# A change to a kernel

A Trainium2 kernel in raw Bass. Each change is traced through the code before it is run; then its result is given, and at the end why.

## The inputs

From the reference program:

~~~python
D_MODEL = 2048
BATCH = 1
SEQ = 256
DEPTH = 1
MIX_WIDTH = D_MODEL
FOURIER_WIDTH = MIX_WIDTH // 2
N_FOURIER_GROUPS = 4
FOURIER_GROUP_DIM = FOURIER_WIDTH // N_FOURIER_GROUPS
ATTN_WIDTH = MIX_WIDTH - FOURIER_WIDTH
HEAD_DIM = 128
N_HEADS = ATTN_WIDTH // HEAD_DIM
WINDOW_DILATIONS = ((128, 1), (512, 4), (2048, 16))
D_FF = 4 * D_MODEL
IN_WIDTH = FOURIER_WIDTH + 3 * ATTN_WIDTH
RMS_EPS = 1e-6
CTX_LEN = 256
GRID_W = 64
N_DIR = 2
MIX_WIDTH_2 = D_MODEL
GLA_HEADS = 4
GLA_WIDTH = MIX_WIDTH_2 // 2
GLA_DV = GLA_WIDTH // GLA_HEADS
GLA_DK = GLA_DV // 2
GLA_LR = 16
GLA_NORMALIZER = 16.0
MLSTM_HEADS = 4
MLSTM_WIDTH = MIX_WIDTH_2 - GLA_WIDTH
MLSTM_DV = MLSTM_WIDTH // MLSTM_HEADS
MLSTM_DK = MLSTM_DV // 2
CHUNK = 64
D_FF_2 = 128 * ((8 * D_MODEL // 3 + 127) // 128)
CONV_K = 3
EPS = 1e-6
PROJ_WIDTH = sum(PROJ_SIZES)
PROJ_SPLITS = tuple(int(s) for s in np.cumsum(PROJ_SIZES)[:-1])
_drawn_inputs = setup_inputs
def setup_inputs(seed=0):
    out = dict(first_inputs(seed))
    for name, value in second_inputs(seed + 1).items():
        if name != "x":
            out[name + "_2"] = value
    return out
def setup_inputs(seed=0):
    import zlib
    import numpy as np
    out = dict(_drawn_inputs(seed))
    spreads = {}
    factors = {'norm_mix_g': 3.703,
     'b_mod_2': 2.698,
     'gla_g_norm_2': 3.257,
     'mlstm_g_norm_2': 4.619,
     'conv_b_2': 23.508,
     'norm_mlp_g': 3.173,
     'g_norm2_2': 3.252}
    for name, (base, spread) in spreads.items():
        noise = np.random.default_rng([zlib.crc32(name.encode()), seed]).standard_normal(out[name].shape)
        drawn = base * np.exp(spread * noise) if base else spread * noise
        out[name] = __import__('jax').numpy.asarray(drawn.astype(out[name].dtype))
    for name, factor in factors.items():
        out[name] = (out[name] * factor).astype(out[name].dtype)
    return out
~~~

## The kernel

This version passes the check below. Parts that the changes do not touch are left out, as marked.

~~~python
import numpy as np
import concourse.bass as bass
from concourse import mybir
from contextlib import ExitStack
F32 = mybir.dt.float32
F32R = mybir.dt.float32r
U8 = mybir.dt.uint8
ALU = mybir.AluOpType
ACT = mybir.ActivationFunctionType
AX = mybir.AxisListType
P = 128
TOK = 256
# ... lines 13 to 24 left out
LR = 16
# ... lines 26 to 47 left out
CONST_A = [("ident", P), ("flip", P), ("suf", P), ("pre", P), ("inc_f", P), ("inc_b", P), ("one16", P),
# ... lines 49 to 56 left out
OFF_A, NA = offsets(CONST_A)
# ... lines 58 to 160 left out
def program(nc, t_in, gates_out, out):
# ... lines 162 to 164 left out
    with ctx:
# ... lines 166 to 193 left out
        K = 1024
# ... lines 195 to 197 left out
        def z_at(name, shape, dt, off, in_u=False):
            size = int(np.prod(shape[1:])) * 4
            if in_u:
                assert off + size <= 32 * K
                return at(name, shape, dt, u0 + off)
            assert Z + off + size <= 229344 - 640, (name, Z + off + size - 229344)
            return at(name, shape, dt, Z + off)
# ... lines 205 to 227 left out
        mod_slots3 = [z_at(f"mod_slot3{n}", [P, D], F32, (24 + 8 * n) * K) for n in range(2)]
        mod_slots2 = [z_at(f"mod_slot2{n}", [P, D], F32, (32 + 8 * n) * K) for n in range(2)]
        diag1 = z_at("diag1", [P, TC, P], F32, 45 * K)
        hg = z_at("hg", [P, TC, D], F32, 0, True)
        gfin1 = z_at("gfin1", [P, D], F32, 52 * K)
        gfin = z_at("gfin", [P, D], F32, 40 * K)
        junk1 = z_at("junk1", [P, 512], F32, 70 * K)
        junk2 = z_at("junk2", [P, 512], F32, 80 * K)
        junk = z_at("junk", [P, D], F32, 72 * K)
        xc = z_at("xc", [P, TC, D], F32, 32 * K)
        zc = z_at("zc", [P, TC, 4, 512], F32, 0)
        mvc = z_at("mvc", [P, TC, H, DV + 2], F32, 16 * K)
        zl = z_at("zl", [P, 10, TC, 512], F32, 0)[:, :, :, :].rearrange("p n t c -> p t n c")
        mv = z_at("mv", [P, TC, H, DV + 2], F32, 40 * K)
        LA = z_at("LA", [P, 2064], F32, 48 * K + 64)
        WK = z_at("WK", [P, 4, 512], F32, 24 * K + 64)
        KE = z_at("KE", [P, 4, 512], F32, 32 * K + 64)
        S0 = z_at("S0", [P, 2, H, DV], F32, 57 * K)
        CN = z_at("CN", [P, 2, H, 258], F32, 65 * K)
        wsr = z_at("wsr", [P, KD, 32], F32, 70 * K)
        wsh = z_at("wsh", [P, KD, 32], F32R, 74 * K)
        wsl = z_at("wsl", [P, KD, 32], F32R, 76 * K)
# ... lines 250 to 256 stand in the diff
        sm = z_at("sm", [P, TC, 32], F32, small)
        gm = z_at("gm", [P, TC, 2, 2, 8], F32, small + 256)
        wcol = z_at("wcol", [P, 2, TC, 8], F32, small + 512)
        ebend = z_at("ebend", [P, 2, H], F32, small + 640)
        mctx = z_at("mctx", [8, 4], F32, small + 704)
        kte = z_at("kte", [P, 512], F32, small + 768)
        gcol = z_at("gcol", [P, 2, 2, TC, 8], F32, small + 768 + 2048)
        hden = z_at("hden", [P, 2, TC, 4], F32, small + 1024 + 2048)
        rst = z_at("rst", [P, 4, TC, 8], F32, small + 768)
        bT = z_at("bT", [P, 2, H, TOK], F32, 0, True)
        gqT = z_at("gqT", [P, H, TOK], F32, 8 * K, True)
        gkT = z_at("gkT", [P, H, TOK], F32, 12 * K, True)
        XX = z_at("XX", [P, 2, H, TOK], F32, 16 * K, True)
        ST = z_at("ST", [P, H, TC, P], F32, 24 * K, True)
        EE = z_at("EE", [P, H, TOK], F32, 28 * K, True)
        EEs = [EE[:, :, :], zl[:, :, 0, :]]
        S1 = [z_at("S1a", [P, H, DV], F32, 0, True), z_at("S1b", [P, H, DV], F32, 52 * K)]
        kte1 = z_at("kte1", [P, 512], F32, 50 * K)
        rows = z_at("rows", [8, 11, TOK], F32, 20 * K, True)
        qI = at("qI", [P, 3, TOK], F32, whi0)
        WW = at("WW", [P, 3, 3, P], F32, whi0 + 3 * K)
        identr = at("identr", [P, P], F32R, whi0 + 3 * K + 4608)
# ... lines 279 to 291 left out
        PSA = ctx.enter_context(nc.psum_tensor("PSA", [P, 8, 512], F32))
# ... lines 293 to 304 left out
        ld = {n: sem("ld_" + n) for n in ("ident", "x0", "x1", "const", "vec", "cb", "lev", "wf", "xc", "ws", "wlr", "gf", "bl", "gh", "c", "gs", "gt", "out")}
# ... lines 306 to 318 left out
        blk2 = {n: sem(n) for n in (
            "ws_split", "nar_ready", "nar_done", "glr_ready", "glr_done", "dec_ready", "dec_done",
# ... lines 321 to 325 left out
            "w_act", "qi_done", "ms_ready", "sw_done", "mo_ready", "den_done", "mo_out", "mo_add", "ss_done", "rs_var", "rs_std", "ws_low",
            "y_done", "fin_done", "fin_act", "inv_done")}
        B = blk2
        ident = ca[:, OFF_A["ident"][0]:OFF_A["ident"][0] + P]
# ... lines 330 to 384 left out
        def _(sp):
            def load(dst, src, name):
                sp.dma_start(dst, src).then_inc(ld[name], 16)
# ... lines 388 to 446 left out
            load(ca[:, 0:P], t_in["const_a"][:, 0:P], "ident")
# ... lines 448 to 450 left out
            def store_gate(x, first):
                sp.dma_start(gates_out[x].rearrange("(k p) -> p k", p=P), modT[:, first:first + KD, 0], allow_slow_non_contiguous=True).then_inc(ld["gs"], 16)
            def load_gate(x):
                sp.wait_ge(ld["gs"], 16 * (x + 1))
                load(gtb[:, :], gates_out[x].partition_broadcast(P), "gt")
            def extra(p):
# ... lines 457 to 473 left out
                if p.name == "inC":
# ... lines 475 to 477 left out
                    load(wlr[:, :, :], t_in["w_lr"], "wlr")
# ... lines 479 to 494 left out
            for n, (t, c) in enumerate(LAST):
                sp.wait_ge(B["fin_done"] if n % 2 else B["fin_act"], n // 2 + 1)
                sp.dma_start(out[t * P:(t + 1) * P, c * 1024:(c + 1) * 1024], h[:, t, c * 1024:(c + 1) * 1024]).then_inc(ld["out"], 16)
            sp.wait_ge(ld["out"], 16 * len(LAST))
        @block.tensor
        def _(pe):
# ... lines 501 to 514 left out
                mm.then_inc(tile_used, 1)
            def mod_columns(bank, g, apart=False):
                pe.wait_ge(row_done, g + 1)
                if apart:
                    pe.wait_ge(mini_done, g)
                for c in range(2):
                    mm = pe.matmul(PSA[:, bank, UW + 2 * c:UW + 2 * c + 2], modrow[:, c * P:(c + 1) * P], cA("sel"), start=True, stop=True)
                mm.then_inc(mini_ready, 1)
            def fill_tiles(f, u, bank):
                for t in range(UNIT):
                    q = f.seq0 + UNIT * u + t
                    mod_tile(bank, q % SLOTS, 16 * (q // SLOTS + 1), t)
            def narrow(x, part):
                if part == 0:
                    pe.wait_ge(B["ws_low"], 1)
                    pe.wait_ge(u_ready, 24 + 8 * x)
                    for k in range(KD):
                        mm = product(PSA[0:32, 4, 0:TOK], wsh[:, k, :], wsl[:, k, :], uhi[:, k, :], ulo[:, k, :], k == 0, k == KD - 1)
                    mm.then_inc(B["nar_ready"], 1)
                elif part == 1:
                    pe.wait_ge(B["glr_done"], x + 1)
                    for t in range(TC):
                        mm = pe.transpose(PSA[:, 5, t * 32:(t + 1) * 32], glrT[:, t * P:(t + 1) * P], ident[0:32, 0:32])
# ... lines 538 to 547 stand in the diff
            def stream(p, u0=None, a0=None, between={}):
                def body(i, part):
                    first = isinstance(i, int) and i == 0
                    for b in range(p.blocks):
                        nblk = p.blk0 + b + i * p.blocks
                        b0 = p.bank(b)
                        new = first and b == 0
                        for t in range(p.per_block):
                            if t == 0 and not (isinstance(nblk, int) and nblk < 2):
                                pe.wait_ge(acc_free, nblk - 1)
                            if new and u0 is not None:
                                if p.kind == "tok":
                                    pe.wait_ge(u_ready, u0 + t + 1)
                            if new and a0 is not None:
                                per = 4 if p.name.startswith("dn1") else 2
                                pe.wait_ge(a_ready, a0 + (min(2 * t + 2, p.k) + per - 1) // per)
                            wh, wl = weights(p, i, b, t)
                            if p.kind == "tok":
                                xh, xl = (ahi, alo) if p.name.startswith("dn") else (uhi, ulo)
                                for kk in range(2):
                                    k = 2 * t + kk
                                    if k >= p.k:
                                        continue
# ... lines 571 to 596 left out
            def transposes(j, ns):
                banks = tp_banks(j)
                for n in ns:
# ... lines 600 to 611 left out
                    for kk in range(2):
                        for t in range(TC):
# ... lines 614 to 621 left out
                            if j in (0, 1, 4):
                                mm = pe.transpose(dst, src, ident)
# ... lines 624 to 629 left out
            pe.wait_ge(ld["ident"], 16)
            for t in range(TC):
                pe.wait_ge(ld[f"x{t}"], 16)
            transposes(0, range(4))
            stream(BY["in1"], u0=0, between=rest_of_transposes(BY["in1"], 0))
            pe.wait_ge(ld["const"], 16)
            pe.wait_ge(ld["cb"], 32)
            pe.wait_ge(ld["wf"], 16)
            pe.wait_ge(acc_free, BY["out1"].blk0)
            for s in range(NH + 3):
# ... lines 640 to 671 left out
                if s < NH:
                    if s >= 1:
                        pe.wait_ge(qk_done, s)
                    for n, c0 in enumerate((1024, 2048)):
                        for t in range(TC):
                            mm = pe.transpose(PSA[:, 4, n * TOK + t * P:n * TOK + (t + 1) * P], z1[:, t, c0 + s * DH:c0 + (s + 1) * DH], ident)
# ... lines 678 to 688 left out
                if 0 <= hd < NH:
# ... lines 690 to 692 left out
                    for kc in range(TC):
                        for t in range(TC):
                            mm = pe.transpose(PSA[:, 6, kc * TOK + t * P:kc * TOK + (t + 1) * P], lg[:, hd % 2, t, kc * P:(kc + 1) * P], ident)
# ... lines 696 to 718 left out
            def gate_matrix_rows(x, bank):
                pe.wait_ge(B["gm_done"], x + 1)
                for kind in range(2):
                    for t in range(TC):
                        dst = PSA[0:8, bank, kind * TOK + t * P:kind * TOK + (t + 1) * P]
                        pe.matmul(dst, gm[:, t, 0, kind, :], ident, start=True, stop=False)
# ... lines 725 to 745 left out
            for z in range(2):
                for t in range(TC):
                    mm = pe.transpose(PSA[:, 7, (2 * z + t) * 8:(2 * z + t + 1) * 8], rows[:, 5 + z, t * P:(t + 1) * P], ident[0:8, 0:8])
# ... lines 749 to 777 left out
            def transposed(blk, b0, done):
                for hd in range(H):
                    for t in range(TC):
                        mm = pe.transpose(PSA[:, b0 + hd // 2, (hd % 2) * TOK + t * P:(hd % 2) * TOK + (t + 1) * P],
                                          zl[:, t, blk, hd * DK:(hd + 1) * DK], ident)
# ... lines 783 to 808 left out
            for m in range(2 * LEVELS):
# ... lines 810 to 832 left out
                if m == 7:
                    pe.wait_ge(B["mr_rev"], 2)
                    pe.wait_ge(B["mt_dve"], 1)
                    for w in range(2):
                        for z in range(2):
                            for t in range(TC):
                                c = ((w * 2 + z) * TC + t) * 8
                                mm = pe.transpose(PSA[:, 0, c:c + 8], rows2[:, (5 if w == 0 else 7) + z, t * P:(t + 1) * P], ident[0:8, 0:8])
# ... lines 841 to 847 left out
            def weights_of_head(hd):
                for z in range(2):
                    e = 4 * z + hd
                    pe.matmul(PSA[:, z, 0:384], selr[0:40, e:e + 1].broadcast_to([40, P]), hl[0:40, z, 2 * z:2 * z + 3, :], start=True, stop=False)
                    diag = PSA[:, z, 0:TOK] if z else PSA[:, z, P:3 * P]
                    pe.matmul(diag, identr[:, :], maskr[z][:, :].unsqueeze(1).broadcast_to([P, 2, P]), start=False, stop=True).then_inc(B["arg_ready"], 1)
                for z in range(2):
                    e = 4 * z + hd
                    inter = hl[0:40, z, 0:2, :] if z else hl[0:40, z, 3:5, :]
                    mm = pe.matmul(PSA[:, 5, z * TOK:(z + 1) * TOK], selr[0:40, e:e + 1].broadcast_to([40, P]), inter, start=True, stop=True)
# ... lines 858 to 917 left out
        def _(act):
# ... lines 919 to 928 left out
            def evacuate(p, i, b):
# ... lines 930 to 932 left out
                if p.evac in ("z1", "zc", "zl"):
                    act.wait_ge(tile_used, end)
                    z = {"z1": z1[:, :, :].rearrange("p t (n c) -> p t n c", c=512), "zc": zc, "zl": zl}[p.evac]
                    if p.evac == "z1":
                        if not isinstance(nb, int) or nb == 0:
                            act.wait_ge(diag_done, 2)
                        for t in range(TC):
                            ins = AF(z[:, t, nb, :], PSA[:, b0 + t, :], ACT.Copy, scale=stat[:, 0, 2 + t:3 + t])
                        ins.then_inc(acc_free, 1)
                        return
                    if p.evac == "zl" and nb >= 10:
                        for t in range(TC):
                            ins = AF(mv[:, t, 2 * nb - 20:2 * nb - 18, 0:DV], PSA[:, b0 + t, :].rearrange("p (e d) -> p e d", e=2), ACT.Copy)
                        ins.then_inc(acc_free, 1)
                        return
                    if p.evac == "zc" and nb >= 4:
                        for t in range(TC):
                            ins = AF(mvc[:, t, 2 * nb - 8:2 * nb - 6, 0:DV], PSA[:, b0 + t, :].rearrange("p (e d) -> p e d", e=2), ACT.Copy)
                        ins.then_inc(acc_free, 1)
                        return
                    func = ACT.Copy if p.evac != "zl" or nb // 2 not in (1, 2) else ACT.Silu if nb // 2 == 1 else ACT.Sigmoid
# ... lines 954 to 960 left out
                if p.kind == "feat":
# ... lines 962 to 968 left out
                    AF(low, PSA[:, b0:b0 + p.main // 2, TOK:2 * TOK], ACT.Copy).then_inc(low_copied, 1)
                if p.evac == "up1":
# ... lines 971 to 976 left out
                    AF(ahi[:, :, :].rearrange("p (n f) t -> p n (f t)", f=4)[:, nb, :], sq[:, :], ACT.Copy).then_inc(a_hi, 1)
# ... lines 978 to 982 left out
            def gated_high(p, i, b):
                nb = i * p.blocks + b
                w = 2 if p.main == 8 else 1
                act.wait_ge(sv_done, nb + 1 + A0[p.name])
                if w == 2:
                    dst = ahi[:, :, :].rearrange("p (n f) t -> p n f t", f=2)[:, nb + p.dest // 2, :, :]
                else:
                    dst = ahi[:, p.dest:p.dest + 1, :]
                AF(dst, sv[:, 0:w, :], ACT.Copy).then_inc(a_hi, 1)
            def parts(p):
                return {0: evacuate, 3: gate_silu, 4: gated_high} if p.evac == "up2" else {0: evacuate}
            def at_once(p):
                for piece in parts(p).values():
                    piece(p, p.iters - 1, p.blocks - 1)
            def split(p, i, b, t):
                n = p.main_at(b, t)
                w = TW
                if p.k == 11 and t == p.per_block - 1:
                    w = NBLK
                act.wait_ge(arrived[n % SLOTS], p.plus_tiles(16 * (n // SLOTS + 1), i, 2))
                AF(whi[:, n % SLOTS, 0:w], raw[:, n % SLOTS, 0:w], ACT.Copy).then_inc(hi_done, 1)
            def mod_rows(bank, g, used):
                act.wait_ge(tile_used, used)
                if not isinstance(g, int) or g:
                    act.wait_ge(mini_ready, g)
# ... lines 1008 to 1014 stand in the diff
                    ch.link(AF(TM[:, :], LA[:, :], ACT.Abs))
                elif part == 1:
                    ch.link(AF(TM[:, :], TM[:, :], ACT.Exp, scale=-1.0))
                else:
                    AF(TM[:, :], TM[:, :], ACT.Ln, bias=1.0).then_inc(B["abs_done"], 1)
            def silu_rows():
                act.wait_ge(ld["c"], 32)
                AF(c_all[:, :], c_all[:, :], ACT.Silu)
                AF(cc_all[:, :], cc_all[:, :], ACT.Silu).then_inc(c_silu, 1)
            def c_silu_again():
                act.wait_ge(ld["c"], 48)
                AF(c_all2[:, :], c_all2[:, :], ACT.Silu).then_inc(c_silu, 1)
            def mods_all_used():
                act.wait_ge(mod_used, BY["out2"].mod0)
            def stream(p, first, between={}, early=0, rest={}):
                def body(i, part):
                    for b in range(p.blocks):
                        for t in range(p.per_block):
                            if isinstance(i, int) and i == 0 and b == 0 and t == 0 and -1 in first:
                                first[-1]()
                            if not (isinstance(i, int) and i == 0 and b == 0 and t < early):
                                split(p, i, b, t)
# ... lines 1037 to 1066 left out
            def deviation(s):
# ... lines 1068 to 1071 left out
                AF(stat[:, s, 2:4], stat[:, s, 0:2], ACT.Sqrt, scale=1.0 / D, bias=cst[:, 63:64]).then_inc(stdd, 1)
            def sum_squares(s, src):
                for t in range(TC):
                    if src is h:
                        act.wait_ge(ld[f"x{t}"], 16)
# ... lines 1077 to 1080 left out
            def transposes_hi(j, A, Bc, ns=range(8)):
                banks = tp_banks(j)
                for n in ns:
                    act.wait_ge(tp_ready, 8 * j + n + 1)
                    if A is None:
                        ins = AF(uhi[:, 2 * n:2 * n + 2, :], PSA[:, banks[n], :], ACT.Copy)
                    else:
                        for kk in range(2):
                            k = 2 * n + kk
                            ins = AF(uhi[:, k, :], PSA[:, banks[n], kk * TOK:(kk + 1) * TOK], ACT.Identity,
                                     scale=A[:, k:k + 1], bias=Bc[:, k:k + 1] if Bc is not None else 0.0)
# ... lines 1092 to 1094 left out
            def start():
                act.wait_ge(ld["vec"], 16)
                AF(cst[:, 0:2 * KD].rearrange("p (k w) -> p w k", w=2),
                   vec[:, OFF_V["c"][0]:OFF_V["c"][0] + 2 * KD].rearrange("p (w k) -> p w k", w=2), ACT.Silu).then_inc(silu_done, 1)
            def mix1():
                for s in range(NH + 3):
                    g = s // 2
                    if s % 2 == 0 and g < NG:
# ... lines 1103 to 1105 left out
                        AF(AB[:, g % 2, 0, :], PSA[:, 0, 0:TOK], ACT.Copy).then_inc(fa_act, 1)
                    if s % 2 == 1 and g < NG:
# ... lines 1108 to 1111 left out
                        AF(nv[:, :, :], halves[:, :, EVEN:TOK], ACT.Copy)
                        AF(re[:, :, 0:EVEN:P], halves[:, :, 0:EVEN:P], ACT.Copy).then_inc(fb_act, 1)
                    g = s // 2 - 1
                    if s % 2 == 0 and 0 <= g < NG:
                        act.wait_ge(fc_ready, g + 1)
                        AF(uhi[:, 2 * g:2 * g + 2, :], PSA[:, 3, :], ACT.Copy).then_inc(fc_hi, 1)
                    if s < NH:
# ... lines 1119 to 1121 left out
                        AF(qk[:, s % 2, :], PSA[:, 4, :], ACT.Copy).then_inc(qk_done, 1)
# ... lines 1123 to 1129 left out
                    if 0 <= hd < NH:
# ... lines 1131 to 1133 left out
                        AF(pT[:, hd % 2, :, :], PSA[:, 6, :], ACT.Copy).then_inc(pt_done, 1)
                    hd = s - 3
                    if 0 <= hd < NH:
                        act.wait_ge(o_ready, hd + 1)
                        AF(uhi[:, 8 + hd, :], PSA[:, 7, 0:TOK], ACT.Copy).then_inc(o_hi, 1)
# ... lines 1139 to 1145 left out
            def narrow_split():
                act.wait_ge(ld["ws"], 16)
                AF(wsh[:, :, :], wsr[:, :, :], ACT.Copy).then_inc(B["ws_split"], 1)
            def context_states():
# ... lines 1150 to 1154 left out
                for n in range(4):
                    act.wait_ge(B["st_ready"], n + 1)
                    AF(S0[:, n // 2, 2 * (n % 2):2 * (n % 2) + 2, :], PSA[:, n, :], ACT.Copy).then_inc(B["st_done"], 1)
                for n in range(8):
                    act.wait_ge(B["cn_ready"], n + 1)
                    AF(CN[:, n // 4, n % 4, :], PSA[:, 4 + n % 2, 0:DV + 2], ACT.Copy).then_inc(B["cn_done"], 1)
            def heads2():
                heads = BY["heads"]
                def decays(m):
# ... lines 1164 to 1168 left out
                    AF(k_, k_, ACT.Exp, scale=-1.0).then_inc(B["e_exp"], 1)
# ... lines 1170 to 1183 left out
                def masks():
                    AF(hl[:, :, :, :].rearrange("p z h c -> p (z h c)"), ident[0:40, 0:1].broadcast_to([40, 10 * P]), ACT.Copy, scale=0.0).then_inc(B["hl_zero"], 1)
                    AF(identr[:, :], ident, ACT.Copy)
                    AF(selr[0:32, :], ident[0:32, 0:8], ACT.Copy)
                    AF(selr[32:64, :], ident[32:64, 32:40], ACT.Copy)
                    for z in range(2):
                        ins = AF(maskr[z][:, :], cA("inc_b" if z else "inc_f"), ACT.Copy, scale=-16.0 * NEG, bias=NEG)
                    ins.then_inc(B["mask_done"], 1)
                def row_highs():
                    act.wait_ge(B["mr_exp"], 2)
                    act.wait_ge(B["hl_zero"], 1)
                    AF(hl[0:8, 0, 1:5, :].rearrange("p (r h) c -> p r (h c)", h=2), rows2[:, 9:11, :], ACT.Copy)
                    AF(hl[0:8, 0, 0, :], rows2[:, 9, P:TOK], ACT.Copy).then_inc(B["hl_hi"], 1)
                    AF(hl[0:8, 1, 0:2, :].rearrange("p h c -> p (h c)"), rows2[:, 10, ::-1], ACT.Copy)
                    AF(hl[0:8, 1, 2:4, :].rearrange("p h c -> p (h c)"), rows2[:, 9, ::-1], ACT.Copy)
                    AF(hl[0:8, 1, 4, :], rows2[:, 9, TOK - 1:P - 1:-1], ACT.Copy).then_inc(B["hl_hi"], 1)
# ... lines 1200 to 1210 left out
                def forward_output(hd):
                    act.wait_ge(B["den_done"], hd + 1)
                    for jc in range(TC):
                        ins = AF(zl[:, jc, (1 if hd < 2 else 7), (hd % 2) * DV:(hd % 2 + 1) * DV], PSA[:, 2 + jc, 0:DV], ACT.Copy, scale=hden[:, 0, jc, 1:2])
# ... lines 1215 to 1220 left out
                AF(bT[:, 0, :, :], PSA[:, 6:8, :], ACT.Copy).then_inc(B["cum_done"], 1)
                act.wait_ge(B["gqt_ready"], 1)
                AF(gqT[:, :, :], PSA[:, 0:2, :], ACT.Copy, scale=DK ** -0.5).then_inc(B["gqt_act"], 1)
                decays(0)
                act.wait_ge(B["cum_ready"], 2)
                AF(bT[:, 1, :, :], PSA[:, 4:6, :], ACT.Copy).then_inc(B["cum_done"], 1)
                for m in range(2 * LEVELS - 1):
# ... lines 1228 to 1237 left out
                    if m == 4:
                        act.wait_ge(B["mt_ready"], 1)
                        AF(mqT[:, :, :], PSA[:, 0:2, :], ACT.Copy).then_inc(B["mt_act"], 1)
                    if m == 6:
                        act.wait_ge(B["w_arg"], 2)
                        AF(rows2[:, 7, :], rows2[:, 8, :], ACT.Exp, scale=-1.0)
# ... lines 1244 to 1250 left out
                for n in range(4):
                    act.wait_ge(B["go_ready"], n + 1)
                    AF(zl[:, n // 2, 6 * (n % 2), :], PSA[:, (2 if n // 2 else 6) + n % 2, :], ACT.Copy).then_inc(B["go_done"], 1)
# ... lines 1254 to 1273 left out
                act.wait_ge(ld["gh"], 16)
# ... lines 1275 to 1278 left out
                act.wait_ge(B["int_ready"], H)
                transposes_hi(4, gains, None, (2, 3))
                split(p, 0, 0, 2)
                split(p, 0, 0, 3)
                head_squares(3)
                deviations(2)
                act.wait_ge(B["mo_ready"], 2 * H)
                split(p, 0, 0, 4)
                transposes_hi(4, gains, None, (4, 5))
                split(p, 0, 0, 5)
                transposes_hi(4, gains, None, (6, 7))
            interlude = {"in1": mix1, "inC": context_states, "inL": heads2, "out2": norm_2}
            def context_squares():
                act.wait_ge(ld["xc"], 32)
                act.wait_ge(a_ready, 4 * GROUPS1)
                sum_squares(2, xc)
            ctx_norm = {(1, 0): context_squares, (1, 3): narrow_split}
            for n in range(4):
                ctx_norm[1, 4 + n] = lambda n=n: transposes_hi(2, colA[:, 2, :], shift(0, 1), (2 * n, 2 * n + 1))
            def latent_squares(nb):
                if nb == 0:
                    act.wait_ge(h_final, 2)
                for t in range(TC):
# ... lines 1302 to 1307 stand in the diff
                sum_squares(0, h)
            between = {"in1": {(0, 7): mix_squares}, "dn1_3": ctx_norm, "inC": lat_norm}
            start()
            before, over = None, {}
            for p in STREAMS:
                rest, over = over, {}
                if before is not None and before.evac == "up2":
                    for d, piece in parts(before).items():
                        last = lambda piece=piece, q=before: piece(q, q.iters - 1, q.blocks - 1)
                        if d and p.per_block * p.blocks > p.lead + 3:
                            rest[divmod(p.lead - 1 + d, p.per_block)] = last
                        elif d > 1:
                            over[0, d - 2] = last
                def flush(q=before, inline=not (rest or over), early_tail=bool(over)):
                    if inline:
                        at_once(q)
                    else:
                        parts(q)[0](q, q.iters - 1, q.blocks - 1)
                        if early_tail and 1 in parts(q):
                            parts(q)[1](q, q.iters - 1, q.blocks - 1)
                    if q.name in interlude:
                        interlude[q.name]()
                if p.name == "in1":
# ... lines 1331 to 1351 left out
            for t, c in LAST[0::2]:
                AF(h[:, t, c * 1024:(c + 1) * 1024], hg[:, t, c * 1024:(c + 1) * 1024], ACT.Copy, scale=stat[:, 6, 2 + t:3 + t]).then_inc(B["fin_act"], 1)
        @block.vector
        def _(dve):
            ch = Chain(dve, dve_step)
            def mod_adds(bank, g):
# ... lines 1358 to 1360 left out
                TT(modT[:, :, :].rearrange("p (n c) w -> p n c w", c=2)[:, g, :, :],
                   PSA[:, bank, UW:UW + 4].rearrange("p (c w) -> p c w", w=2), bm.unsqueeze(2).broadcast_to([P, 2, 2]),
                   ALU.add).then_inc(mini_done, 1)
            TT, TS, STT, CP = dve.tensor_tensor, dve.tensor_scalar, dve.scalar_tensor_tensor, dve.tensor_copy
            def evacuate(p, i, b):
# ... lines 1366 to 1380 left out
                if p.evac == "gres":
                    dve.wait_ge(tile_used, end)
                    hb = h[:, :, :].rearrange("p t (n c) -> p t n c", c=512)[:, :, nb, :]
                    if nb == 0 or not isinstance(nb, int):
                        dve.wait_ge(ld["gt"], 16 if p.name == "out2" else 32)
# ... lines 1386 to 1394 left out
                    if p.name == "dn2_2":
                        dve.wait_ge(acc_free, p.blk0 + nb + 1)
                        dve.wait_ge(h_part, PARTED.index(p.name) * 4 + nb + 1)
                        if nb == 0:
                            dve.wait_ge(ld["gf"], 32)
                        cols = slice(nb * NBLK, (nb + 1) * NBLK)
                        TT(hg[:, :, cols], h[:, :, cols], gfin[:, cols].unsqueeze(1).broadcast_to([P, TC, NBLK]), ALU.mult).then_inc(evac_step, 1)
# ... lines 1402 to 1440 left out
            def gated_low(p, i, b):
# ... lines 1442 to 1450 left out
                TT(dl, sv[:, 0:w, :], dh, ALU.subtract).then_inc(a_ready, 1)
# ... lines 1452 to 1461 left out
            def evacuate_low(p, i, b):
# ... lines 1463 to 1465 left out
                TT(alo[:, :, :].rearrange(f4, f=4)[:, nb, :], sq[:, :], ahi[:, :, :].rearrange(f4, f=4)[:, nb, :],
                   ALU.subtract).then_inc(a_ready, 1)
            def split(p, i, b, t):
                n = p.main_at(b, t)
                w = TW
                if p.k == 11 and t == p.per_block - 1:
                    w = NBLK
                dve.wait_ge(hi_done, p.main0 + b * p.per_block + t + 1 + i * p.per_iter)
                TT(wlo[:, n % SLOTS, 0:w], raw[:, n % SLOTS, 0:w], whi[:, n % SLOTS, 0:w], ALU.subtract).then_inc(lo_done, 1)
            def mod_sum(p, i, b, j, who, vectors):
                m = p.mod_no(b, j)
                slot = {"inC": mod_slots3, "inL": mod_slots2}.get(p.name, mod_slots)[m % 2]
                col = p.mod_col(i, b, j)
                last = who == vectors - 1
                if who == 0:
                    dve.wait_ge(mod_here[m % 2], p.counted(16 * (m // 2 + 1), i, 8 * p.mods_per_iter))
                    dve.wait_ge(c_silu, 2 if p.name == "inL" else 1)
                    if m:
                        dve.wait_ge(mod_used, p.counted(m, i, p.mods_per_iter))
                else:
                    dve.wait_ge(mod_half, p.mod_col(i, b, j) + 1)
                by = cc_all if who else c_all2 if p.name == "inL" else c_all
                ins = STT(slot[:, :] if last else mod_junk[:, :], slot[:, :], 1.0, by[:, :], ALU.mult, ALU.mult, accum_out=modT[:, col, who:who + 1])
                ins.then_inc(mod_used if last else mod_half, 1)
            def add_biases(upto, lo, hi, who):
                dve.wait_ge(mod_used, upto)
# ... lines 1492 to 1498 stand in the diff
                ch.link(dve.memset(gm[:, :, :, :, :], 0.0))
                for z in range(2):
                    c = 16 + 8 * z
                    TT(gm[:, :, z, 0, 4 * z:4 * z + 4], sm[:, :, c:c + 4], bgate[:, 8 * z:8 * z + 4].unsqueeze(1).broadcast_to([P, TC, 4]), ALU.add)
                    TT(LAf[:, :, z, :], sm[:, :, c + 4:c + 8], bgate[:, 8 * z + 4:8 * z + 8].unsqueeze(1).broadcast_to([P, TC, 4]), ALU.add)
            def gates_mid(x):
                dve.wait_ge(ld["bl"], 16)
                dve.wait_ge(B["dec_ready"], x + 1)
                for t in range(TC):
                    ins = TT(LA[:, t * 1024:(t + 1) * 1024], PSA[:, 4 + 2 * t:6 + 2 * t, :], blr[:, :, :], ALU.add)
                ins.then_inc(B["dec_done"], 1)
            def gates_end(x):
                dve.wait_ge(B["abs_done"], x + 1)
                STT(LA[:, :], LA[:, :], 0.0, TM[:, :], ALU.min, ALU.subtract).then_inc(B["gate_done"], 1)
                dve.wait_ge(B["gate_done"], x + 1)
                for z in range(2):
                    ins = CP(gm[:, :, z, 1, 4 * z:4 * z + 4], LAf[:, :, z, :])
                ins.then_inc(B["gm_done"], 1)
            def stream(p, first, between={}, early=0, rest={}):
                def body(i, part):
                    for b in range(p.blocks):
                        for t in range(p.per_block):
# ... lines 1521 to 1548 left out
            def masks_as_bytes():
                dve.wait_ge(ld["lev"], 16)
                ch.link(CP(levels[:, :], lev_in[:, :]))
            def summed(s):
                c = list(SUMMED.values()).index(s)
                dve.wait_ge(sq_part, 8 * (c + 1))
                dve.tensor_reduce(stat[:, s, 0:2], part[:, :, :], axis=AX.X, op=ALU.add).then_inc(varr, 1)
# ... lines 1556 to 1558 left out
            def diagonals(s, where):
                for t in range(TC):
                    TS(where[:, t, :], ident, stat[:, s, 2 + t:3 + t], None, ALU.mult).then_inc(diag_done, 1)
            def transposes_lo(j, A, Bc, ns=range(8)):
# ... lines 1563 to 1571 left out
                for n in ns:
# ... lines 1573 to 1575 left out
                    if A is None:
                        TT(ulo[:, 2 * n:2 * n + 2, :], PSA[:, banks[n], :], uhi[:, 2 * n:2 * n + 2, :], ALU.subtract).then_inc(u_ready, 1)
                        continue
                    for kk in range(2):
# ... lines 1580 to 1582 left out
                        ins = STT(dst, PSA[:, banks[n], cols], A[:, k:k + 1], uhi[:, k, :], ALU.mult, ALU.subtract)
# ... lines 1584 to 1591 left out
            def modulated(n, scale, who, g):
                m = modT[:, scale * KD:(scale + 1) * KD, who]
# ... lines 1594 to 1600 left out
            def mix1():
                dve.wait_ge(ld["const"], 16)
                dve.wait_ge(ld["cb"], 32)
                for s in range(NH + 3):
# ... lines 1605 to 1612 left out
                    if s % 2 == 1 and g < NG:
# ... lines 1614 to 1616 left out
                        TT(re[:, :, TOK - 1:P:-1], inner, nv[:, :, :], ALU.subtract).then_inc(fb_done, 1)
                    g = s // 2 - 1
                    if s % 2 == 0 and 0 <= g < NG:
                        dve.wait_ge(fc_hi, g + 1)
                        TT(ulo[:, 2 * g:2 * g + 2, :], PSA[:, 3, :], uhi[:, 2 * g:2 * g + 2, :], ALU.subtract).then_inc(fc_lo, 1)
# ... lines 1622 to 1637 left out
                    if 0 <= hd < NH:
                        dve.wait_ge(o_hi, hd + 1)
                        TT(ulo[:, 8 + hd, :], PSA[:, 7, 0:TOK], uhi[:, 8 + hd, :], ALU.subtract).then_inc(o_lo, 1)
                    if 6 <= s < 10:
                        split(BY["out1"], 0, 0, s - 6)
            def final(s, after, ts=range(TC)):
                dve.wait_ge(ld["gf"], 16)
                for t in ts:
                    STT(h[:, t, :], h[:, t, :], stat[:, s, 2 + t:3 + t], gfin1[:, :], ALU.mult, ALU.mult).then_inc(after, 1)
            def narrow_split():
                dve.wait_ge(B["ws_split"], 1)
                TT(wsl[:, :, :], wsr[:, :, :], wsh[:, :, :], ALU.subtract).then_inc(B["ws_low"], 1)
            def norm_mlp():
                transposes_lo(1, v_("g_mlp"), None)
            def mlp_scale():
                summed(1)
# ... lines 1654 to 1661 left out
            def context_states():
# ... lines 1663 to 1678 left out
                for n in range(4):
                    z, t = n // 2, n % 2
                    TT(WK[:, n, :].rearrange("p (e k) -> p e k", e=H), zc[:, t, 1, :].rearrange("p (e k) -> p e k", e=H),
                       wcol[:, z, t, 4 * z:4 * z + 4].unsqueeze(2).broadcast_to([P, H, DK]), ALU.mult).then_inc(B["wk_done"], 1)
            def heads2():
                heads = BY["heads"]
                STf = ST[:, :, :, :].rearrange("p e t j -> p (e t) j")
                def from_mid(m):
# ... lines 1687 to 1697 left out
                    TT(out_, b_, at_mid.broadcast_to(list(out_.shape)), ALU.subtract).then_inc(B["e_sub"], 1)
# ... lines 1699 to 1708 left out
                def take(m):
# ... lines 1710 to 1717 left out
                    mask = mask.unsqueeze(1).broadcast_to([P, 8, P // (2 * L), L])
# ... lines 1719 to 1735 left out
                def row_chain(part):
                    if part == 0:
                        gate_rows_sum(1, rows2, 0)
                    elif part == 1:
                        ch.link(TT(rows2[:, 5, :], rows2[:, 0, :], rows2[:, 2, :], ALU.subtract))
# ... lines 1741 to 1751 left out
                def row_lows():
                    dve.wait_ge(B["hl_hi"], 2)
                    TT(hl[32:40, 0, 1:5, :].rearrange("p (r h) c -> p r (h c)", h=2), rows2[:, 9:11, :],
                       hl[0:8, 0, 1:5, :].rearrange("p (r h) c -> p r (h c)", h=2), ALU.subtract)
                    TT(hl[32:40, 0, 0, :], rows2[:, 9, P:TOK], hl[0:8, 0, 0, :], ALU.subtract).then_inc(B["hl_lo"], 1)
                    TT(hl[32:40, 1, 0:2, :].rearrange("p h c -> p (h c)"), rows2[:, 10, ::-1], hl[0:8, 1, 0:2, :].rearrange("p h c -> p (h c)"), ALU.subtract)
                    TT(hl[32:40, 1, 2:4, :].rearrange("p h c -> p (h c)"), rows2[:, 9, ::-1], hl[0:8, 1, 2:4, :].rearrange("p h c -> p (h c)"), ALU.subtract)
                    TT(hl[32:40, 1, 4, :], rows2[:, 9, TOK - 1:P - 1:-1], hl[0:8, 1, 4, :], ALU.subtract).then_inc(B["hl_lo"], 1)
# ... lines 1760 to 1774 left out
                diag = ident.unsqueeze(1).broadcast_to([P, 8, P])
# ... lines 1776 to 1846 left out
                dve.wait_ge(ld["gh"], 16)
# ... lines 1848 to 1860 left out
                transposes_lo(4, gains, None, (4, 5))
                first_split(5)
                transposes_lo(4, gains, None, (6, 7))
            def first_split(t):
                split(BY["out2"], 0, 0, t)
            def out2():
                dve.wait_ge(mini_done, BY["out2"].unit0)
                modulated(5, 4, 0, "g_n2")
                summed(5)
                inverse_rms(5)
                diagonals(5, diag0)
                transposes_lo(5, colA[:, 5, :], shift(3, 0))
            interlude = {"in1": mix1, "inC": context_states, "inL": heads2, "out2": out2}
            def context_diagonals():
                add_biases(BY["inC"].mod0, 0, FOR_BOTH, 2)
                add_biases(BY["inC"].mod0, FOR_BOTH, FOR_BOTH + FOR_MLP, 1)
                modulated(2, 1, 1, "g_n1")
                inverse_rms(2)
                diagonals(2, diag0)
            def latent_diagonals():
                modulated(3, 1, 0, "g_n1")
                inverse_rms(4)
# ... lines 1883 to 1889 stand in the diff
            between = {"in1": {(1, 1): mix_inverse}, "dn1_3": ctx_norm, "inC": lat_norm}
            for n in range(4):
                ctx_norm[1, 4 + n] = lambda n=n: transposes_lo(2, colA[:, 2, :], shift(0, 1), (2 * n, 2 * n + 1))
            start()
            before, over = None, {}
            for p in STREAMS:
                rest, over = over, {}
                if before is not None and before.evac in ("up1", "up2"):
                    for d, piece in parts(before).items():
                        last = lambda piece=piece, q=before: piece(q, q.iters - 1, q.blocks - 1)
                        if d and p.per_block * p.blocks > p.lead + 3:
                            rest[divmod(p.lead - 1 + d, p.per_block)] = last
                        elif d > 1:
                            over[0, d - 2] = last
                def flush(q=before, inline=not (rest or over), early_tail=bool(over)):
                    if inline:
                        at_once(q)
                    else:
                        parts(q)[0](q, q.iters - 1, q.blocks - 1)
                        if early_tail and 1 in parts(q):
                            parts(q)[1](q, q.iters - 1, q.blocks - 1)
                    if q.name in interlude:
# ... lines 1912 to 1916 left out
                elif p.name == "inC":
                    first = {p.lead - 1: flush, p.lead: lambda: (summed(3), inverse_rms(3)), p.lead + 1: lambda: final(3, h_final, (0,)),
# ... lines 1919 to 1931 left out
            summed(6)
# ... lines 1933 to 1937 left out
def constants():
    s = np.arange(P)
    t = np.arange(TOK)
    a = {"ident": np.eye(P), "flip": np.eye(P)[::-1], "suf": (s[:, None] > s[None, :]) / 16.0, "pre": (s[:, None] < s[None, :]) / 16.0,
# ... lines 1942 to 1944 left out
    const_a = np.concatenate([a[n] for n, _ in CONST_A], axis=1).astype(np.float32)
# ... lines 1946 to 1951 left out
    b = {"dft_half": chunks(np.concatenate([cos[:, :EVEN], sin[:, 1:P]], axis=1)), "dft_cos": chunks(cos), "dft_nsin": chunks(-sin),
         "dist": chunks(d), "logcount": chunks(logcount)}
    const_b = np.concatenate([b[n] for n, _ in CONST_B], axis=1).astype(np.float32)
# ... lines 1955 to 1962 left out
    levels = np.concatenate(lv, axis=1).astype(np.float32)
# ... lines 1964 to 1971 left out
    k, n = w.shape
    return np.ascontiguousarray(w.reshape(2, 8, P, n // P, P).transpose(3, 0, 2, 1, 4)).reshape(-1, P, TW)
def columns(v):
    return np.asarray(v).reshape(-1, P).T
def layout(x, norm_mix_g, w_in, w_fourier, w_out, norm_mlp_g, w_up, w_down, norm_final_g, c_2, ctx_2, c_ctx_2, w_mod_2, b_mod_2,
           g_norm1_2, g_norm2_2, w_in_2, gla_w_lr_2, gla_b_lr_2, mlstm_b_gate_2, gla_g_norm_2, mlstm_g_norm_2, w_out_2, w_up_2,
           conv_w_2, conv_b_2, w_down_2, g_final_2):
    t = dict(constants())
    t["x"], t["ctx"] = np.asarray(x)[0], np.asarray(ctx_2)[0]
    t["w_in"] = token_tiles(np.asarray(w_in)[0])
    t["w_out"] = token_tiles(np.asarray(w_out)[0])
    t["w_up"] = feature_tiles(np.asarray(w_up)[0])
    t["w_down"] = np.concatenate([token_tiles(np.asarray(w_down)[0, q * 2048:(q + 1) * 2048]) for q in range(GROUPS1)])
    t["w_fourier"] = np.asarray(w_fourier)[0].reshape(NG, 2, P, 256).transpose(2, 0, 1, 3)
    w = np.asarray(w_mod_2)[0]
    t["w_mod_rows"] = np.ascontiguousarray(w[:, 0:UNIT_COL * P].T).reshape(UNIT_COL, P, D)
    t["w_mod"] = unit_tiles(w[:, UNIT_COL * P:])
    t["c_rows"] = np.stack([np.asarray(c_2).reshape(-1), np.asarray(c_ctx_2).reshape(-1)])
    w = np.asarray(w_in_2)[0]
    at, part = 0, {}
    for name, n in (("gq", 512), ("gk", 512), ("gv", 1024), ("gg", 1024), ("lr", 16), ("mq", 512), ("mk", 512), ("mv", 1024),
                    ("mo", 1024), ("mg", 16)):
        part[name] = w[:, at:at + n]
# ... lines 1995 to 2001 stand in the diff
    t["w_out2"] = token_tiles(np.asarray(w_out_2)[0])
    w = np.asarray(w_up_2)[0].reshape(D, 2, F2, P).transpose(0, 2, 1, 3).reshape(D, 2 * DFF2)
    t["w_up2"] = feature_tiles(w)
    w = np.asarray(w_down_2)[0]
    t["w_down2"] = np.concatenate([token_tiles(w[g * 2048:(g + 1) * 2048]) for g in range(2)])
    t["w_down2b"] = w[4096:].reshape(GROUP2[2], P, 4, NBLK).transpose(2, 1, 0, 3).reshape(4, P, GROUP2[2] * NBLK)
    t["g_final1"], t["g_final2"] = np.asarray(norm_final_g), np.asarray(g_final_2)
    conv = np.asarray(conv_w_2)[0].reshape(9, F2, P).transpose(2, 1, 0).reshape(P, F2 * 9)
    vec = {"g_mix": columns(norm_mix_g), "g_mlp": columns(norm_mlp_g), "g_n1": columns(g_norm1_2), "g_n2": columns(g_norm2_2),
           "c": columns(c_2), "cc": columns(c_ctx_2), "b_mod": columns(b_mod_2), "conv_w": conv, "conv_b": columns(conv_b_2)}
    t["vec"] = np.concatenate([vec[n] for n, _ in VEC], axis=1)
    return {n: np.ascontiguousarray(a) for n, a in t.items()}
def build(nc, arrays):
    t_in = {n: nc.dram_tensor("in_" + n, a.shape, mybir.dt.from_np(a.dtype), kind="ExternalInput").ap() for n, a in arrays.items()}
    out = nc.dram_tensor("out_0", (TOK, D), F32, kind="ExternalOutput").ap()
    gates_out = nc.dram_tensor("gate_rows", (2, D), F32, kind="Internal").ap()
    program(nc, t_in, gates_out, out)
def kernel(**inputs):
    import concourse.bacc as bacc
    from concourse.bass_utils import run_bass_kernel_spmd
    arrays = layout(**inputs)
    nc = bacc.Bacc("TRN2", target_bir_lowering=False, num_devices=1)
    build(nc, arrays)
    r = run_bass_kernel_spmd(nc, [{"in_" + n: a for n, a in arrays.items()}], core_ids=[0])
    return np.asarray(r.results[0]["out_0"]).reshape(1, TOK, D)
~~~

## The check

Each version is built for the chip and then run in the instruction-level simulator with its race detector on. The run must end, and the outputs must be finite and agree with the reference within bounds. A version can fail by a data race, a semaphore race, a deadlock, NaN or inf, wrong values, a read of memory that it has not written, or a refusal by the build. The simulator fills memory that was never written with NaN and refuses most reads of bytes that still belong to an earlier tile. The race detector takes semaphore waits and drains, with what follows from them, as order. Queue order serves between TensorE's matmuls and transposes, except in the row-tile case below; on another engine it does not order a compute instruction's write after an earlier compute instruction's read, whatever the distance. It also counts as data races, when nothing orders them, two engines on one PSUM bank and 32-partition quadrant, reads included; two matmuls from different row tiles of one tiling mode into one bank and quadrant; and two Pool instructions in which different Q7 cores both read or both write the same 16 partitions, the cores being counted from each operand's start partition. A wait on an engine's compute instruction covers its earlier compute instructions. Most reads of SBUF or PSUM bytes last written under another tensor's name are refused, padding included.

## Change 1, to the kernel above

~~~diff
--- before.py
+++ after.py
@@ -250,7 +250,10 @@
         blr = z_at("blr", [P, 2, 512], F32, 78 * K)
         TM = z_at("TM", [P, 2064], F32, 22 * K)
         glrT = z_at("glrT", [32, TOK], F32, 39 * K)
-        wlr = z_at("wlr", [LR, 2, 512], F32, 40 * K + 64)
+        wlr = z_at("wlr", [80, 2, 512], F32, 40 * K + 64)
+        wl3 = z_at("wl3", [80, 2, 512], F32R, 40 * K + 64)
+        wl_high = z_at("wl_high", [80, 2, 512], F32R, 48 * K)
+        lr3 = z_at("lr3", [80, TOK], F32R, 46 * K)
         qB = z_at("qB", [P, 2, H, TOK], F32, 74 * K)
         gtb = z_at("gtb", [P, D], F32, 74 * K)
         small = 82 * K
@@ -538,10 +541,10 @@
                     mm.then_inc(B["glr_ready"], 1)
                 else:
                     pe.wait_ge(B["nar_done"], x + 1)
-                    pe.wait_ge(ld["wlr"], 16)
+                    pe.wait_ge(B["ws_low"], 2)
                     for t in range(TC):
                         for z in range(2):
-                            mm = pe.matmul(PSA[:, 4 + 2 * t + z, :], glrT[0:LR, t * P:(t + 1) * P], wlr[:, z, :], start=True, stop=True)
+                            mm = pe.matmul(PSA[:, 4 + 2 * t + z, :], lr3[0:80, t * P:(t + 1) * P], wl3[0:80, z, :], start=True, stop=True)
                     mm.then_inc(B["dec_ready"], 1)
             def narrow_parts(x):
                 return {(0, 4): lambda: narrow(x, 0), (0, 6): lambda: narrow(x, 1), (1, 1): lambda: narrow(x, 2)}
@@ -1008,7 +1011,15 @@
                 AF(modrow[:, :], PSA[:, bank, 0:UW], ACT.Copy).then_inc(row_done, 1)
             def low_rank(x):
                 act.wait_ge(B["nar_ready"], x + 1)
+                act.wait_ge(B["ws_split"], 2)
+                AF(lr3[0:LR, :], PSA[0:LR, 4, 0:TOK], ACT.Copy)
+                AF(lr3[64:64 + LR, :], PSA[0:LR, 4, 0:TOK], ACT.Copy)
                 AF(glrT[:, :], PSA[0:32, 4, 0:TOK], ACT.Copy).then_inc(B["glr_done"], 1)
+            def low_rank_weights():
+                act.wait_ge(ld["wlr"], 16)
+                AF(lr3[0:80, :], ident[0:80, 0:1].broadcast_to([80, TOK]), ACT.Copy, scale=0.0)
+                AF(wl_high[64:80, :, :], wlr[64:80, :, :], ACT.Copy)
+                AF(wl3[0:64, :, :], wlr[0:64, :, :], ACT.Copy).then_inc(B["ws_split"], 1)
             def gates(x, part):
                 if part == 0:
                     act.wait_ge(B["dec_done"], x + 1)
@@ -1302,6 +1313,7 @@
                     part_square("lat", nb, t)
             lat_norm = {(1, nb): lambda nb=nb: latent_squares(nb) for nb in range(4)}
             lat_norm[1, 4] = lambda: deviation(4)
+            lat_norm[0, 5] = low_rank_weights
             def mix_squares():
                 act.wait_ge(c_done, 1)
                 root_table(0)
@@ -1492,7 +1504,12 @@
                 bm = v_("b_mod")[:, lo:hi].unsqueeze(2).broadcast_to([P, hi - lo, who])
                 ch.link(TT(modT[:, lo:hi, 0:who], modT[:, lo:hi, 0:who], bm, ALU.add))
             LAf = LA[:, 2048:2064].rearrange("p (t z h) -> p t z h", t=TC, z=2)
+            def low_rank_weights():
+                dve.wait_ge(B["ws_split"], 2)
+                TT(wl3[64:80, :, :], wlr[64:80, :, :], wl_high[64:80, :, :], ALU.subtract).then_inc(B["ws_low"], 1)
             def gates(x):
+                dve.wait_ge(B["glr_done"], x + 1)
+                TT(lr3[32:32 + LR, :], glrT[0:LR, :], lr3[0:LR, :], ALU.subtract)
                 dve.wait_ge(B["glr_ready"], x + 1)
                 CP(sm[:, :, :], PSA[:, 5, 0:64]).then_inc(B["nar_done"], 1)
                 dve.wait_ge(B["nar_done"], x + 1)
@@ -1883,7 +1900,7 @@
                 dve.wait_ge(tp_ready, 24)
                 diagonals(4, diag1)
             ctx_norm = {(1, 1): context_diagonals, (1, 3): narrow_split}
-            lat_norm = {(1, 3): lambda: summed(4), (1, 5): latent_diagonals}
+            lat_norm = {(0, 6): low_rank_weights, (1, 3): lambda: summed(4), (1, 5): latent_diagonals}
             def mix_inverse():
                 dve.wait_ge(stdd, 1)
                 dve.reciprocal(stat[:, 0, 2:4], stat[:, 0, 2:4]).then_inc(diag_done, 2)
@@ -1995,7 +2012,8 @@
         at += n
     t["w_in2"] = token_tiles(np.concatenate([part[n] for n in ("gq", "mq", "gg", "mo", "gk", "mk", "gv", "mv")], axis=1))
     t["w_in2_narrow"] = np.concatenate([part["lr"], part["mg"]], axis=1).reshape(KD, P, 32).transpose(1, 0, 2)
-    t["w_lr"] = np.asarray(gla_w_lr_2)[0].transpose(1, 0, 2)
+    w = np.asarray(gla_w_lr_2)[0].transpose(1, 0, 2)
+    t["w_lr"] = np.concatenate([w, np.zeros_like(w), w, np.zeros_like(w), w])
     t["b_lr"] = np.asarray(gla_b_lr_2)[0]
     t["b_gate"] = np.asarray(mlstm_b_gate_2)[0].reshape(16)
     t["g_heads"] = columns(np.concatenate([np.tile(np.asarray(gla_g_norm_2)[0], H), np.tile(np.asarray(mlstm_g_norm_2)[0], H)]))
~~~

### Trace

1. Hunks in order.
 - Layout: `wlr` grows from 16 to 80 partitions at 40K+64. `wl3` (F32R) shares its bytes. `wl_high` is new at 48K and `lr3` at 46K.
 - PE `narrow` part 2 waits `ws_low` 2 instead of `ld["wlr"]`. It multiplies `lr3[0:80]` by `wl3[0:80]` into banks 4 to 7.
 - ACT `low_rank` waits `ws_split` 2 and writes `lr3[0:16]` and `lr3[64:80]`. New ACT `low_rank_weights` increments `ws_split`.
 - ACT `lat_norm[0, 5]` is new.
 - DVE gains `low_rank_weights` (increments `ws_low`), and `gates` gains a wait and a subtract.
 - DVE `lat_norm` gains (0, 6).
 - Host `w_lr` becomes five stacked blocks.

2. Sizes. `wlr`/`wl3`: 2·512·4 = 4096 bytes, 40K+64 to 44K+64. `lr3`: 256·4 = 1024, 46K to 47K. `wl_high`: 48K to 52K. All lie below `small` at 82K, so no limit is neared. The host concatenation of five (16, 2, 512) blocks gives (80, 2, 512), matching the DMA into `wlr[:, :, :]`.

3. Arithmetic. `lr3` holds the rounded value in rows 0:16, the remainder (`glrT[0:LR] - lr3[0:LR]`) in 32:48, and the rounded value in 64:80; the rest is zero. `wl3` holds rounded w in 0:16 and 32:48, rounded zeros in 16:32 and 48:64, and `wlr - wl_high` in 64:80. The sum is hi·whi + lo·whi + hi·wlo. Only lo·wlo is dropped, so values stay close to fp32.

4. Written under the right name? PE reads `wl3[0:80]`: rows 0:64 come from ACT's `AF(wl3[0:64...], wlr[0:64...])`, rows 64:80 from DVE's `TT(wl3[64:80...])`. DVE reads `wlr[64:80]`, which nothing has yet overwritten under `wl3`, and `wl_high[64:80]`, which ACT wrote. PE reads `lr3[0:80]`, all zeroed by `AF(lr3[0:80, :], ident...broadcast..., scale=0.0)` and then partly overwritten. No byte is missing.

5. Operand rules. The outputs start at partitions 0, 32 and 64 and span 80, 64 or 16 rows, each staying inside what its start allows. The DVE subtract takes `glrT[0:16]` and `lr3[0:16]`, both starting in quadrant 0; the other takes two operands at 64. So the two-quadrant hang described by the Trainium skill on the Vector engine does not arise. Both matmul operands are F32R from partition 0, with N = 512 filling one bank; the producers write the F32R dtype.

6. Context trip, x = 0. ACT `low_rank_weights`: waits `ld["wlr"]` 16 and raises `ws_split` from 1 (from `narrow_split` in dn1_3) to 2. DVE waits 2 and raises `ws_low` from 1 to 2. `low_rank(0)` waits `nar_ready` 1 and `ws_split` 2; that second wait also orders the zero fill before the row writes on the same engine. `glr_done` 1 follows on the third copy and covers the two earlier ones. DVE `gates(0)` waits `glr_done` 1, subtracts, then `CP(...)` raises `nar_done` to 1. The subtract has no increment, but PE's wait on `nar_done` covers DVE's earlier instruction. PE then waits `ws_low` 2, which carries the `wl3[0:64]` write through ACT's `ws_split`. All matmul operands are ordered.

7. Can these semaphores be met by the wrong increment? `ws_split` is raised only by ACT and `ws_low` only by DVE, each in program order, with dn1_3 before inC. The old waits for 1 still mean the narrow split. No ambiguity.

8. Latent trip, x = 1. Does `low_rank(1)` overwrite `lr3` while PE or DVE still reads the x = 0 data? It waits `nar_ready` 2, raised by PE's `narrow(1, 0)`, after the x = 0 decay matmuls on PE; PE had already waited `nar_done` 1, past DVE's subtract. DVE's second write to `lr3[32:48]` waits `glr_done` 2, which lies behind the same point. Both write-after-read pairs are ordered.

9. `wl_high` lies under `LA` (48K+64 on). DVE reads `wl_high`, then `gates_mid(0)` writes `LA` on DVE, where queue order is not enough. `dve.wait_ge(B["dec_ready"], x + 1)` follows PE's `ws_low` 2 wait, which follows the read. `LAf` starts at 56K+64, outside. `gfin1` starts at 52K, the exact end of `wl_high`, so `final(3)` is untouched.

10. `lr3` neighbours. `xc` spans 32K to 48K, so both `wlr` and `lr3` sit on it. ACT's first `lr3` write follows `ld["wlr"]`, whose DMA already had to follow the `xc` reads because `wlr` lay on `xc` before; the SP wait itself is left out. `diag1` ends at 46K. `KE` ends at 32K+64+8K = 40K+64, exactly where `wlr` starts, so the context states leave the weights alone.

11. Must rows 16:32 and 48:64 of `lr3` and all of `wl3` survive to x = 1? `mv` (40K to 48K+64) and `mod_slots2[1]` (40K to 48K) cover them. Both also cover the old `wlr`, which was read by the same matmul at x = 1, so any ordering that protected `wlr` until `dec_ready` 2 protects `lr3` as well. The waits before the DMAs into `mod_slots2` and the value of `end` in the printed `tile_used` wait ahead of ACT's `mv` copies are left out.

12. Deadlock? ACT at (0, 5) waits a DMA; DVE at (0, 6) waits ACT; PE at (1, 1) waits DVE. This chain is acyclic if the SP issues `wlr` early in inC and if ACT's `low_rank(0)` comes after (0, 5). The call sites of `low_rank` and `gates` and the SP waits are left out. A key collision with `lat_norm[0, 5]` or a late load would hang; nothing printed shows either. `nar_ready` 1 comes from PE (0, 4), so a call before (0, 5) on ACT, which runs ahead splitting weights, is unlikely.

13. PSUM: ACT reads bank 4 three times before `glr_done`; PE rewrites bank 4 after `nar_done`, which DVE raises after waiting `glr_done`. Bank 5 is rewritten after DVE's `CP`. Ordered.

14. Weighing: no printed line gives a fault. The riskiest new access is `lr3[32:48]` being written by an instruction with no increment; `CP(...).then_inc(B["nar_done"], 1)` closes it. The remaining risk is a hang from the unseen placement of `low_rank(0)` and the `wlr` load. The forecast is that the version will pass.

Verdict before the run: it passes the check (chance of passing: 79 in 100).

### Result

The version passed the check. It also gave the right result on a Trainium2 chip.

## Why change 1 passed

A near version failed with a data race:

~~~text
RaceCondition: Single-core race (core 0)
WRITE(lr3_120) without proper synchronization with prior op WRITE(lr3_120) which is Activation instruction #572, but this WRITE is only synchronized with Activation instructions through #569.
Prior Instruction I-14585 : ACT Activation wait:S[ld_wlr]>=16 out=[dt.float32r@lr3_120_set:[[256, 80], [1, 256]]] in=[dt.float32@ca_54_set:[[900, 80], [0, 256]], 0, 0, 0] func=ActivationFunctionType.Copy 
Current Instruction I-14591 : ACT Activation wait:S[nar_ready]>=1 out=[dt.float32r@lr3_120_set:[[256, 16], [1, 256]]] in=[dt.float32@PSA_set+2048:[[4096, 16], [1, 256]], 0, 1, 0] func=ActivationFunctionType.Copy 
~~~

From that version to this one:

~~~diff
--- before.py
+++ after.py
@@ -1012,4 +1012,5 @@
             def low_rank(x):
                 act.wait_ge(B["nar_ready"], x + 1)
+                act.wait_ge(B["ws_split"], 2)
                 AF(lr3[0:LR, :], PSA[0:LR, 4, 0:TOK], ACT.Copy)
                 AF(lr3[64:64 + LR, :], PSA[0:LR, 4, 0:TOK], ACT.Copy)
~~~

The place most easily broken is the zero fill of `lr3` on ACT: `AF(lr3[0:80, :], ident[0:80, 0:1]..., scale=0.0)` in `low_rank_weights`, followed on the same engine by `AF(lr3[0:LR, :], PSA[0:LR, 4, 0:TOK], ACT.Copy)` and the copy into `lr3[64:64 + LR, :]`. Both write the same bytes, and the first copy would otherwise wait only for `nar_ready`, which PE raises without having waited for the fill.

The kept line is `act.wait_ge(B["ws_split"], 2)` in `low_rank`. The second `ws_split` increment sits on the last copy of `low_rank_weights`, after the fill, and a wait on an engine's compute instruction covers its earlier compute instructions.

The near version lacks exactly that line. Its message names the pair: prior I-14585, output `lr3` with 80 partitions, waiting `ld_wlr`; current I-14591, output `lr3` with 16 partitions from `PSA`, waiting `nar_ready`. It adds that the current write was synchronized with ACT only through #569, while the fill is #572. So the deciding rule, shown by the message, is that ACT queue order does not order two writes to the same bytes; a wait or an explicit drain must. The other new accesses that the printed lines settle are ordered by `ld["wlr"]`, `ws_split` at 2, `glr_done`, `nar_done`, `ws_low` at 2, `nar_ready` at 2 and `dec_ready`.

The trace in hindsight. The forecast was right. Step 6 decided it: the `ws_split` wait "also orders the zero fill before the row writes on the same engine", which is the near version's missing line. Step 14 nevertheless ranked `lr3[32:48]` as the riskiest access, while the message points at `lr3[0:16]` against the fill.



Steps 10, 11 and 12 rested on left-out lines: the SP wait before `load(wlr[:, :, :], t_in["w_lr"], "wlr")`, the waits before the DMAs into `mod_slots2`, the value of `end` in the wait ahead of ACT's `mv` copies, and where `low_rank` and `gates` are called. The pass settles these for the simulated schedule, and the chip run gave the right result.

To carry over. When a change adds a fill of a whole buffer and later partial writes to it on the same ScalarE queue, check that the later writes come after an explicit drain, or after a wait that follows from the completion of the fill or of a later ScalarE compute instruction, since queue order alone was reported as a race.
